# A change to a kernel

A Trainium2 kernel in Tile. Each change is traced through the code before it is run; then its result is given, and at the end why.

## The inputs

From the reference program:

~~~python
D_MODEL = 1024
BATCH = 1
SEQ = 128
DEPTH = 1
DEC_BATCH = 1
DEC_SEQ = 512
PAST_LEN = 128
GRID_W = 64
D_HYENA = 1024
N_HEADS = 16
HEAD_DIM = 64
D_ATTN = N_HEADS * HEAD_DIM
WIN_ROWS_MAX = 8
WIN_COLS = 16
FILTER_EMB = 33
FILTER_BANDS = (FILTER_EMB - 1) // 2
FILTER_HIDDEN = 64
DECAY_TARGET = 1e-2
FAST_DECAY_PCT = 0.3
SLOW_DECAY_PCT = 1.5
MIN_DECAY = math.log(DECAY_TARGET) / SLOW_DECAY_PCT
MAX_DECAY = math.log(DECAY_TARGET) / FAST_DECAY_PCT
DECAY_SHIFT = 0.05
LN_EPS = 1e-5
ALPHA = (2.0 * DEPTH) ** 0.25
BETA = (8.0 * DEPTH) ** -0.25
D_IN = 4 * D_HYENA + 4 * D_ATTN + 2 * D_MODEL
NEG_INF = -1e30
kernel_name = "hyena_natten_gated_deepnorm_step"
_drawn_inputs = setup_inputs
def setup_inputs(seed: int = 0) -> dict:
    key = jax.random.key(seed)
    ks = jax.random.split(key, 24)
    def nrm(k, shape, s):
        return jax.random.normal(k, shape, jnp.float32) * s
    return {
        "x_prompt": nrm(ks[0], (BATCH, SEQ, D_MODEL), 1.0),
        "x_sample": nrm(ks[1], (DEC_BATCH, DEC_SEQ, D_MODEL), 1.0),
        "c": nrm(ks[2], (DEC_BATCH, D_MODEL), 1.0),
        "cache_k": nrm(ks[3], (DEC_BATCH, DEPTH, PAST_LEN, N_HEADS, HEAD_DIM), 1.0),
        "cache_v": nrm(ks[4], (DEC_BATCH, DEPTH, PAST_LEN, N_HEADS, HEAD_DIM), 1.0),
        "c_ctx": nrm(ks[5], (D_MODEL,), 1.0),
        "w_ada": nrm(ks[6], (DEPTH, D_MODEL, 3 * D_MODEL), 0.5 * D_MODEL ** -0.5),
        "b_ada": nrm(ks[7], (DEPTH, 3 * D_MODEL), 0.02),
        "w_in": nrm(ks[8], (DEPTH, D_MODEL, D_IN), D_MODEL ** -0.5),
        "conv_w": nrm(ks[9], (DEPTH, 3, 3 * D_HYENA), 0.5),
        "conv_b": nrm(ks[10], (DEPTH, 3 * D_HYENA), 0.02),
        "filt_w1": nrm(ks[11], (DEPTH, FILTER_EMB, FILTER_HIDDEN), FILTER_EMB ** -0.5),
        "filt_b1": nrm(ks[12], (DEPTH, FILTER_HIDDEN), 0.1),
        "filt_w2": nrm(ks[13], (DEPTH, FILTER_HIDDEN, FILTER_HIDDEN), FILTER_HIDDEN ** -0.5),
        "filt_b2": nrm(ks[14], (DEPTH, FILTER_HIDDEN), 0.1),
        "filt_w3": nrm(ks[15], (DEPTH, FILTER_HIDDEN, 2 * D_HYENA), 0.1 * FILTER_HIDDEN ** -0.5),
        "filt_freq": 1.0 + nrm(ks[16], (DEPTH, 2, FILTER_HIDDEN), 0.1),
        "hyena_d": nrm(ks[17], (DEPTH, D_HYENA), 0.5),
        "rpb": nrm(ks[18], (DEPTH, N_HEADS, 2 * WIN_ROWS_MAX - 1, 2 * WIN_COLS - 1), 0.1),
        "w_bh": nrm(ks[19], (DEPTH, D_HYENA, D_MODEL), BETA * D_HYENA ** -0.5),
        "w_ba": nrm(ks[20], (DEPTH, D_ATTN, D_MODEL), BETA * D_ATTN ** -0.5),
        "w_out": nrm(ks[21], (DEPTH, D_MODEL, D_MODEL), BETA * D_MODEL ** -0.5),
        "ln_g": 1.0 + nrm(ks[22], (DEPTH, D_MODEL), 0.01),
        "ln_b": nrm(ks[23], (DEPTH, D_MODEL), 0.01),
    }
def setup_inputs(seed=0):
    import zlib
    import numpy as np
    out = dict(_drawn_inputs(seed))
    spreads = {}
    factors = {'c': 2.863,
     'cache_k': 8.0,
     'cache_v': 8.0,
     'conv_w': 3.017,
     'conv_b': 8.0,
     'filt_w1': 4.364,
     'filt_b1': 8.0,
     'filt_w2': 4.569,
     'filt_b2': 8.0,
     'filt_w3': 4.2,
     'filt_freq': 8.0,
     'hyena_d': 4.01,
     'rpb': 8.0,
     'w_bh': 3.058,
     'w_ba': 4.928,
     'w_out': 2.879,
     'ln_g': 5.65,
     'ln_b': 5.817}
    for name, (base, spread) in spreads.items():
        noise = np.random.default_rng([zlib.crc32(name.encode()), seed]).standard_normal(out[name].shape)
        drawn = base * np.exp(spread * noise) if base else spread * noise
        out[name] = __import__('jax').numpy.asarray(drawn.astype(out[name].dtype))
    for name, factor in factors.items():
        out[name] = (out[name] * factor).astype(out[name].dtype)
    return out
~~~

## The kernel

This version passes the check below. Parts that the changes do not touch are left out, as marked.

~~~python
import math
from contextlib import ExitStack
import numpy as np
import concourse.bass as bass
import concourse.tile as tile
from concourse import mybir
from concourse._compat import with_exitstack
F32 = mybir.dt.float32
F32R = mybir.dt.float32r
AF = mybir.ActivationFunctionType
ALU = mybir.AluOpType
PSUM = bass.MemoryType.PSUM
D = 1024
LP = 128
LS = 512
NK = 8
NT = 640
HALF = 320
PC = 0
SC = 128
# ... lines 21 to 26 left out
BIG = 1e30
T_Q, T_K, T_V, T_GA, T_MH, T_MA, T_BH, T_BA, T_WO = 32, 40, 48, 56, 64, 72, 80, 88, 96
# ... lines 29 to 35 left out
TWIN = ((0, 320), (320, 704), (320, 704), (704, 1024))
@with_exitstack
def tile_hyena_natten_step(ctx: ExitStack, tc: tile.TileContext, a, o):
    nc = tc.nc
    P = 128
    def f(ap):
        return ap.bitcast(F32)
# ... lines 43 to 48 left out
    def load_to(dst, src):
        ins = nc.sync.dma_start(dst, src)
        last[:] = [ins]
        if pinned[0]:
            tc.keep_in_program_order(ins)
    def weave(main, side, n_main, n_side):
        done, taken = 0, 0
        for _ in main:
            done += 1
            while taken * n_main < done * n_side:
                if next(side, StopIteration) is StopIteration:
                    break
                taken += 1
        for _ in side:
            pass
    def now(gen):
        while True:
            try:
                next(gen)
            except StopIteration as end:
                return end.value
    left, right = ctx.enter_context(ExitStack()), ctx.enter_context(ExitStack())
    const = left.enter_context(tc.tile_pool(name="const", bufs=1))
    wp = left.enter_context(tc.tile_pool(name="wp", bufs=2))
    yhp = left.enter_context(tc.tile_pool(name="yhp", bufs=1))
    hp = right.enter_context(tc.tile_pool(name="hp", bufs=1, side="right"))
    ps_mm = ctx.enter_context(tc.tile_pool(name="ps_mm", bufs=4, space=PSUM))
    ps_ax = ctx.enter_context(tc.tile_pool(name="ps_ax", bufs=4, space=PSUM))
    def aux(name):
        return ps_ax.tile([P, 512], F32, tag="aux", name=name)
    def acc(name):
        return ps_mm.tile([P, 512], F32, tag="mm", name=name)
    def split(dst_h, dst_l, src, eng=None):
        hi = nc.scalar.activation(dst_h, src, AF.Copy)
        return hi, (eng or nc.vector).tensor_tensor(dst_l, src, f(dst_h), op=ALU.subtract)
    def row(pool, tag, name, dt=F32, bufs=NK + 1, n=NT):
        return pool.tile([P, NT + 4 if tag == "yh" else NT], dt, tag=tag, bufs=bufs, name=name)[:, :n]
    out = {"x0": {}}
    dram = ctx.enter_context(tc.tile_pool(name="dram", bufs=1, space=bass.MemoryType.DRAM))
    yh_d, ya_d, mh_d, ma_d, yu_d = (dram.tile([NK, P, NT], F32, tag=t, name=t) for t in ("yh_d", "ya_d", "mh_d", "ma_d", "yu_d"))
    v_d = dram.tile([4, P, 1280], F32, tag="v_d", name="v_d")
    tok_d = dram.tile([16, P, NT], F32, tag="tok_d", name="tok_d")
    def load_pack(i):
        pack = const.tile([P, sum(n for _, n in PACKS[i])], F32, tag=f"pack{i}", name=f"pack{i}")
        load_to(pack[:], a[f"pack{i}"])
        c0 = 0
        for name, n in PACKS[i]:
            out[name] = pack[:, c0 : c0 + n]
            c0 += n
    load_pack(0)
    cc, sel = out["cc"], out["sel"]
    bss = const.tile([P, 2, NK], F32, tag="bss", name="bss")
    hH = hp.tile([P, NK, NT], F32R, tag="hH", name="hH")
    hL = hp.tile([P, NK, NT], F32R, tag="hL", name="hL")
    st = const.tile([P, NK, 32], F32, tag="st", name="st")
    early, raws, banks = {}, {}, {}
    def wraw(i):
        raws[i] = wp.tile([P, 1024], F32, tag="raw", name=f"raw{i}")
        load_to(raws[i][:], a["wall"][i])
    def wtile(i, eng=None, dst=None, width=P):
        if i in early:
            return early.pop(i)
        if i not in raws:
            wraw(i)
        if dst is None:
            wh = wp.tile([P, 1024], F32R, tag="wh", name=f"wh{i}")
            wl = wp.tile([P, 1024], F32R, tag="wl", bufs=3, name=f"wl{i}")
            dst = [wh[:]], [wl[:]]
        raw, n = raws.pop(i), 1024 // len(dst[0])
        if eng == "dma":
            (wh,), (wl,) = dst
            nc.scalar.activation(wl, raw[:], AF.Copy, scale=-1.0)
            nc.gpsimd.dma_start(wl, a["wall"][i], accum_op=ALU.add)
            nc.scalar.activation(wh, raw[:], AF.Copy)
        else:
            for j, (wh, wl) in enumerate(zip(*dst)):
                split(wh, wl, raw[:, n * j : n * j + n], eng)
        return [[w[c // n][:, c % n : c % n + width] for c in range(0, 1024, width)] for w in dst]
    def mm3(out, lh, ll, rh, rl, start=True, stop=True):
        nc.tensor.matmul(out, lh, rh, start=start, stop=False, skip_group_check=True)
        nc.tensor.matmul(out, lh, rl, start=False, stop=False, skip_group_check=True)
        nc.tensor.matmul(out, ll, rh, start=False, stop=stop, skip_group_check=True)
    def bank(i, ps_pair=None):
        return ps_pair or [acc(f"mm{i}_{hf}") for hf in range(2)]
    def accumulate(ps, w, k, xh, xl, lead=(0, 1, 2)):
        passes = (w[0], xh), (w[0], xl), (w[1], xh)
        for i in lead:
            wt, x = passes[i]
            for hf in range(2):
                nc.tensor.matmul(
                    ps[hf][:, :HALF], wt[k], x[:, hf * HALF : (hf + 1) * HALF],
                    start=(i == 0 and k == 0), stop=(i == lead[2] and k == NK - 1), skip_group_check=True,
                )
    def proj(i, xh=None, xl=None, eng=None, dst=None):
        if i in banks:
            return banks.pop(i)
        w = wtile(i, eng, dst)
        ps = bank(i)
        for k in range(NK):
            accumulate(ps, w, k, xh[k] if xh else hH[:, k], xl[k] if xl else hL[:, k])
            if k < NK - 1:
                yield
        return ps
# ... lines 152 to 154 left out
    hw = hy.enter_context(tc.tile_pool(name="hw", bufs=1, side="right"))
    hwa_stack = ctx.enter_context(ExitStack())
    hwa = hwa_stack.enter_context(tc.tile_pool(name="hwa", bufs=1))
    def temp(tag, name, bufs=1):
# ... lines 159 to 163 left out
    def sin_layer(n, fs, w, src, dst):
        ar = temp("e", f"arg{n}")[:n]
        kr = temp("plus", f"turns{n}")[:n]
        ps = [aux(f"ps_f{n}{hf}") for hf in range(2)]
# ... lines 168 to 216 left out
        def begin(i, dst=None, ps_pair=None):
# ... lines 218 to 223 left out
        spare = const.tile([P, 1], F32, tag="spare", name="spare")
# ... lines 225 to 277 left out
                w9 = hw.tile([P, 2, 1024], F32R, tag="X", name="w9")
# ... lines 279 to 291 left out
        raw = out["dft"]
# ... lines 293 to 296 left out
        for nd, src in ((ndH, dftH), (ndL, dftL)):
# ... lines 298 to 350 left out
        s2 = src(2)
# ... lines 352 to 379 left out
        pp = aux(f"fp{q}")
# ... lines 381 to 401 left out
        lo, hi = yield from proj(i, eng="dma")
# ... lines 403 to 414 left out
    CS = (slice(0, HALF), slice(HALF, NT))
    def gate(th, p, one=1.0):
        nc.vector.scalar_tensor_tensor(th, th, one, p[:, :HALF], op0=ALU.add, op1=ALU.mult)
    def gate_tile(i, dst, eng=None):
        ps = yield from proj(i, eng=eng)
        for p, cs in zip(ps, CS):
            nc.scalar.activation(dst[:, cs], p[:, :HALF], AF.Tanh, scale=0.5)
            gate(dst[:, cs], p)
# ... lines 423 to 460 left out
        X = hw.tile([P, 10, 256], F32, tag="X", name=f"X{q}")
# ... lines 462 to 481 left out
        pp = aux(f"p_X{q}")
# ... lines 483 to 555 left out
    def values(m, home=None):
        w = [wtile(T_V + 2 * m + i, "dma", width=256) for i in range(2)]
        ps = [acc(f"v{m}_{i}") for i in range(2)]
        def passes(k):
            wh, wl = w[k // 4][0][k % 4], w[k // 4][1][k % 4]
            return ((hH, wh, k == 0, False), (hL, wh, False, False), (hH, wl, False, k == NK - 1))
        for half in range(2):
            ks = range(4 * half, 4 * half + 4)
            for k in ks:
                for x, wk, first, last in passes(k):
                    for t in range(4):
                        nc.tensor.matmul(
                            ps[t // 2][:, t % 2 * 256 : t % 2 * 256 + 256], x[:, k, P * t : P * t + P], wk,
                            start=first and t % 2 == 0, stop=last, skip_group_check=True,
                        )
                yield
            if half:
                parts = [ps[0][:], ps[1][:]]
            else:
                pe = acc(f"ve{m}")
            for k in ks:
                for x, wk, first, last in passes(k):
                    nc.tensor.matmul(pe[:, :256], x[:, k, P * 4 :], wk, start=first, stop=last, skip_group_check=True)
            yield
        if home is None:
            v = out[f"v{m}"] = slot(m, "v", f"v{m}")
            for c, p in ((0, parts[0]), (512, parts[1]), (1024, pe[:, :256])):
                nc.scalar.activation(v[:, c : c + p.shape[-1]], p, AF.Copy)
        else:
            for i, p in enumerate(parts):
                v = hwa.tile([P, NG + 1], F32, tag="cv", bufs=2, name=f"v{m}_{i}")
                nc.scalar.activation(v[:, :512], p, AF.Copy)
                nc.scalar.activation(v[:, 512:640], pe[:, 128 * i : 128 * i + 128], AF.Copy)
                nc.sync.dma_start(home[m][:, 512 * i : 512 * i + 512], v[:, :512])
                nc.sync.dma_start(home[m][:, 1024 + 128 * i : 1152 + 128 * i], v[:, 512:640])
                if i == 0:
                    nc.sync.dma_start(o["new_v"][:, m * 256 : m * 256 + 256], v[:, :256])
            yield
            return
        nc.sync.dma_start(o["new_v"][:, m * 256 : m * 256 + 256], v[:, :256])
        yield
# ... lines 597 to 601 left out
    SUMS = ("t2", "t3", "t1", "t4")
    def token_sums(r):
# ... lines 604 to 609 left out
        def keep(name, t):
            at_ = 4 * SUMS.index(name) + 2 * r
            hi, lo = (row(yhp, "yh", f"{name}{r}{i}", F32R) for i in range(2))
# ... lines 613 to 615 left out
        nc.vector.tensor_tensor(a_, part(hH, 0, 1), part(hL, 0, 1), op=ALU.add)
        yield
        nc.vector.tensor_tensor(b_, part(hH, 0, 0), a_, op=ALU.subtract)
        nc.vector.tensor_tensor(b_, b_, part(hL, 0, 0), op=ALU.add)
# ... lines 620 to 622 left out
        nc.vector.tensor_tensor(a_, part(hH, 1, 1), a_, op=ALU.subtract)
        nc.vector.tensor_tensor(a_, a_, part(hL, 1, 1), op=ALU.add)
# ... lines 625 to 631 left out
        step(b_, 1, 0, ALU.subtract)
# ... lines 633 to 635 left out
    def braid(x, y):
        gens = [x, y]
        while gens:
            for g in list(gens):
                if next(g, StopIteration) is StopIteration:
# ... lines 641 to 643 left out
    def chain(*gens):
        for g in gens:
            yield from g
    with tc.manual_schedule(engines={mybir.EngineType.PE, mybir.EngineType.DVE, mybir.EngineType.Activation}):
        prologue()
    tc.keep_in_program_order(last[0])
    head = quarter_head(0)
    next(head)
    dft_consts()
    weave(head, filter_spectrum(0), 2 + NK, N_FILTER)
    pinned[0] = False
    sums = chain(token_sums(0), token_sums(1))
    def along(main, side, every):
        for i, _ in enumerate(main):
            if i % every == 0:
                next(side, None)
            yield
    for q in range(3):
        weave(along(chain(quarter_head(q + 1), quarter_tail(q), values((2, 3, 1)[q], v_d)), sums, 6),
              chain(long_conv(q), braid(long_conv_back(q), filter_spectrum(q + 1))), 6 * NK + N_VALUES, N_CONV + N_BACK + N_FILTER)
    ident = out["ident"]
    def rows(h):
        return slice(64 * h, 64 * h + 64)
    def blk(b, n):
        return slice(LP + 64 * b, LP + 64 * (b + n))
    PS_ = slice(PC, PC + LP)
    SLOT = dict(q=NT, ql=NT, k=896, kl=896, v=5 * 256)
    def slot(j, tag, name, dt=F32):
        pool = out["slots_l" if j % 2 == 0 else "slots_q" if tag[0] == "q" else "slots_r"]
        return pool.tile([P, SLOT[tag]], dt, tag=tag, name=name)
    def whole(t):
# ... lines 675 to 681 stand in the diff
        parts = (
            ((slice(256, 576), slice(0, HALF)),) if hf else
            ((slice(0, 128), slice(0, 128)), (slice(128, 256), slice(192, 320)), (slice(576, NT), B7))
# ... lines 685 to 700 stand in the diff
        parts = (
            ((slice(128, 192), whole, src[:, :64]), (slice(320, 832), heads_of, two(src[:, 64:HALF]))) if hf else
            ((slice(704, 768), whole, src[:, B7]), (slice(0, 128), whole, src[:, B01]), (KP, whole, src[:, PS_]))
        )
        for cs, shape, x in parts:
            nc.scalar.activation(shape(k[:, cs]), x, AF.Copy, scale=sign)
        if not hf:
# ... lines 708 to 723 stand in the diff
        yield from quarter_tail(3)
# ... lines 725 to 734 stand in the diff
    def attention_setup():
        nonlocal at, sp, tp
        hy.close()
        sp = ac.enter_context(tc.tile_pool(name="sp", bufs=1, side="right"))
        tp = left.enter_context(tc.tile_pool(name="tp", bufs=1))
# ... lines 740 to 759 stand in the diff
        load_to(tm[:], a["bias"][hd])
        return tm
    def score(dst, j, qs, ks):
        q, ql, k, kl = (out[f"{t}{j}"] for t in ("q", "ql", "k", "kl"))
        for i, (x, y) in enumerate(((q, k), (ql, k), (q, kl))):
            for h in range(2):
                nc.tensor.matmul(dst[h], x[rows(h), qs], y[rows(h), ks], start=i == 0, stop=i == 2, skip_group_check=True)
    def scores(j, b, s):
# ... lines 768 to 808 stand in the diff
        nc.tensor.matmul(dst, lhs, rhs, start=start, stop=stop, skip_group_check=True)
    head = {}
    def block_scores(n, s):
        j, b = divmod(n, 4)
        if b == 0:
            cv = at.tile([P, P], F32, tag="cacheV", bufs=2, name=f"cv{j}")
            load_to(cv[:], a["cv"][:, j * P : j * P + P])
# ... lines 816 to 852 stand in the diff
            for h in range(2):
                lhs = head[j]["cv"][:, rows(h)] if t is None else val(j, t, h)
                pvm(o_[rows(h)], lhs, head[j]["t", b][h][:, i * P : i * P + P], i == 0, i == 2)
        gated(j, o_, *((slice(192 + P * b, 320 + P * b),) if b < 3 else (slice(576, NT), B7)))
    def prompt_values(j, o_):
        for h in range(2):
            pvm(o_[rows(h)], val(j, 0, h), head[j]["t", 2][h][:, 384:], True, True)
        gated(j, o_, PS_)
    def tiled(i):
        ns = [n for n in (2 * i, 2 * i + 1) if n < 4 * NK]
        ss = {n: [aux(f"s{n}_{h}") for h in range(2)] for n in ns} or {0: [aux(f"ov{i}_{h}") for h in range(2)]}
        spare = [t[:, 384:] for n, pair in ss.items() if n % 4 or not ns for t in pair]
        for n in ns:
            block_scores(n, ss[n])
        for n in (2 * i - 4, 2 * i - 3):
            if n >= 0:
                block_values(n, spare.pop(0))
        j, b = divmod(2 * i - 4, 4)
        if b == 2 and j >= 0:
            if not spare:
# ... lines 873 to 885 stand in the diff
            yield
            if 0 < i < 17:
                turned(i)
# ... lines 889 to 896 stand in the diff
            return lambda i, k: tok[name][i][k // 2][:, HALF * (k % 2) : HALF * (k % 2) + HALF]
        i0, j = int(name[1]) - 1, int(name[2]) - 1
        return lambda i, k: (hH, hL)[i][:, 4 * i0 + k, CS[j]]
# ... lines 900 to 995 stand in the diff
            return slot(0, ("q", "ql", "k", "kl")[i], f"yhs{i}", F32R)[:, :NT]
        return row(yhp, "yh", f"yhs{i}", F32R)[:] if i < 13 else row(tp, "tr", f"yhs{i}", F32R, 4)[:]
    yhH, yhL, yraw = [], [], {}
    def yh_raw(n):
        if n not in (4, 5):
            if n % 2 == 0:
                out["stage"] = slot(0, "v", f"yhraw{n}")
            yraw[n] = out["stage"][:, NT * (n % 2) : NT * (n % 2) + NT]
        else:
            yraw[n] = slot(1, ("q", "ql")[n % 2], f"yhraw{n}")[:]
        load_to(yraw[n], yh_d[n])
    def yh_split(n):
# ... lines 1008 to 1047 stand in the diff
        yh_split(n)
        if n in (3, 4):
            yh_raw(n + 3)
    mp = tail.enter_context(tc.tile_pool(name="mp", bufs=1, side="right"))
    lp = left.enter_context(tc.tile_pool(name="lp", bufs=1))
    yaHs, yaLs = (hp.tile([P, NK, NT], F32R, tag=t, name=f"ya_{t}") for t in ("hH", "hL"))
    yaH, yaL = ([t[:, n] for n in range(NK)] for t in (yaHs, yaLs))
    gbc = lp.tile([P, 2, D], F32, tag="gbc", name="gbc")
    def gate_rows():
        for k in range(NK):
            raw = slot(k % 2, "v", f"gate{k}")[:, :D]
            load_to(raw, a["wgate"][k])
            yield
            for c in range(2):
                s_ = st[:, k, c : c + 1]
                if k == 0:
                    ins = nc.vector.tensor_scalar_mul(gbc[:, c], raw, s_)
                else:
                    ins = nc.vector.scalar_tensor_tensor(gbc[:, c], raw, s_, gbc[:, c], op0=ALU.mult, op1=ALU.add)
                if c == 0:
                    tc.keep_in_program_order(ins)
    wo = {}
    def wo_row(t, i, n):
        return lp.tile([P, D], F32R, tag=f"{t}{i}", name=f"{t}{i}_{n}")[:]
    def out_weight(k):
        raw = wp.tile([P, D], F32, tag="raw", name=f"wo{k}")
        load_to(raw[:], a["wall"][T_WO + k])
        if k < 4:
            wh, wl = (wo_row(t, k, T_WO + k) for t in ("woh", "wol"))
        else:
            if k < 6:
                wh = slot(k - 4, "v", f"woh{k}", F32R)[:, :D]
            else:
                wh = wp.tile([P, D], F32R, tag="wh", name=f"woh{k}")[:]
            if k == 5:
                wl = wp.tile([P, D], F32R, tag="raw", name="wol5")[:]
            else:
                wl = wp.tile([P, D], F32R, tag="wl", bufs=3, name=f"wol{k}")[:]
        wo[k] = wh, wl
        split(wh, wl, raw[:])
    def mixed(src, n, tag, bufs):
        th = row(mp, tag, f"{tag}{n}", bufs=bufs)
        load_to(th[:], src[n])
        return th
    side = gate_rows()
    mhs = []
    for n in range(NK):
        ps = now(proj(T_BH + n, yhH, yhL, dst=[[wo_row(t, 0, T_BH + n)] for t in ("woh", "wol")] if n == 2 else None))
        wraw(T_BH + n + 2)
        th = mixed(mh_d, n, "mh", NK)
        mhs.append(th)
        for p, cs in zip(ps, CS):
            gate(th[:, cs], p)
        raw = slot(1, ("q", "ql")[n % 2], f"yaraw{n}")
# ... lines 1102 to 1107 left out
    def gate_bias():
        quarter = lp.tile([P, 1], F32R, tag="quarter", name="quarter")
        nc.scalar.activation(quarter[:], eps[:], AF.Copy, scale=0.0, bias=0.25)
        b0 = wp.tile([P, D], F32, tag="raw", name="b0")
        load_to(b0[:], a["rows"][0:1].to_broadcast([P, D]))
        for c in range(2):
            for c0, n in ((0, 384), (384, 384), (768, 256)):
                cs = slice(c0, c0 + n)
                gt = out["slots_r"].tile([P, 2, 384], F32R, tag="kl" if (c0 // 384 + c) % 2 else "k", name="gt")
# ... lines 1117 to 1122 left out
    for n in range(NK):
        ps = now(proj(T_BA + n, yaH, yaL))
        if n < NK - 2:
            wraw(T_BA + n + 2)
        th = mixed(ma_d, n, "ma", 3)
        for p, cs in zip(ps, CS):
# ... lines 1129 to 1142 left out
        c0 = PC if t == 0 else SC + (t - 1) * P
# ... lines 1144 to 1148 left out
        for part in parts:
# ... lines 1150 to 1166 left out
        for i, (src, c, n) in enumerate(ps):
# ... lines 1168 to 1175 left out
        ins = nc.vector.reciprocal(mv[:, 2:3], mv[:, 2:3])
# ... lines 1177 to 1195 left out
        ps = out_tile(t, ((0, 512), (512, 256), (768, 256)) if t == 4 else ())
# ... lines 1197 to 1224 left out
        for i, fn in enumerate((np.cos, np.sin)):
# ... lines 1226 to 1238 left out
    return np.roll(t.reshape(8, 8, 8, 1024).transpose(1, 0, 2, 3), 1, axis=0).reshape(512, 1024)
# ... lines 1240 to 1249 left out
    wall = np.concatenate(
        [ktiles(w_in[:, : 48 * 128]), w_v, ktiles(w_in[:, 56 * 128 :]), ktiles(g["w_bh"][0]), ktiles(g["w_ba"][0]), g["w_out"][0].reshape(8, 128, 1024)], axis=0)
# ... lines 1252 to 1262 left out
    bias = np.full((16, 128, 1024), -BIG, np.float32)
# ... lines 1264 to 1267 left out
    spans = (
        (0, 24, 64, np.maximum(qc - 8, 0)), (320, 16, 0, qc), (576, 16, 128, qc - 16), (832, 24, 0, 8 + np.minimum(qc - 8, 0)),
    )
    for c, w, b0, lo in spans:
# ... lines 1272 to 1281 left out
        wall=wall, convw=convw, hyd=g["hyena_d"][0].reshape(8, 128).T,
        fw1=g["filt_w1"][0], fw2=np.concatenate([w2, w2], axis=1), fw3=np.concatenate([w3, w3], axis=0),
        fs1=np.stack([b1, fr[0]], axis=1), fs2=np.concatenate([fs2, fs2], axis=0),
        bias=bias, ck=ck, cv=g["cache_v"][0, 0].reshape(128, 1024),
# ... lines 1286 to 1288 left out
    for i, parts in enumerate(PACKS):
        pack, c0 = np.zeros((128, sum(n for _, n in parts)), np.float32), 0
# ... lines 1291 to 1313 left out
~~~

## The check

Each version is built for the chip and then run in the instruction-level simulator with its race detector on. The run must end, and the outputs must be finite and agree with the reference within bounds. A version can fail by a data race, a semaphore race, a deadlock, NaN or inf, wrong values, a read of memory that it has not written, or a refusal by the build. The simulator fills memory that was never written with NaN and refuses most reads of bytes that still belong to an earlier tile. Tile gives a tile its slot at its first write; tiles of one tag take their slots in the order in which the code first writes them, while other ready work may be reordered; a deadlock over slots is found when the kernel is built. The race detector takes semaphore waits and drains, with what follows from them, as order. Queue order serves between TensorE's matmuls and transposes, except in the row-tile case below; on another engine it does not order a compute instruction's write after an earlier compute instruction's read, whatever the distance. It also counts as data races, when nothing orders them, two engines on one PSUM bank and 32-partition quadrant, reads included; two matmuls from different row tiles of one tiling mode into one bank and quadrant; and two Pool instructions in which different Q7 cores both read or both write the same 16 partitions, the cores being counted from each operand's start partition. A wait on an engine's compute instruction covers its earlier compute instructions. Most reads of SBUF or PSUM bytes last written under another tensor's name are refused, padding included.

## Change 1, to the kernel above

~~~diff
--- before.py
+++ after.py
@@ -675,7 +675,9 @@
         return t
     def heads_of(t):
         return two(t)[:, :, :P]
-    def q_half(j, hf, src):
+    def at_once(fn):
+        fn()
+    def q_half(j, hf, src, then=at_once):
         if f"q{j}" not in out:
             out[f"q{j}"], out[f"ql{j}"] = [slot(j, t, f"{t}{j}", F32R) for t in ("q", "ql")]
         q, ql = out[f"q{j}"], out[f"ql{j}"]
@@ -685,16 +687,18 @@
         )
         for cs, ss in parts:
             nc.scalar.activation(q[:, cs], src[:, ss], AF.Copy, scale=0.125)
-        for cs, ss in parts:
-            nc.vector.scalar_tensor_tensor(ql[:, cs], src[:, ss], 0.125, f(q[:, cs]), op0=ALU.mult, op1=ALU.subtract)
+        def lows():
+            for cs, ss in parts:
+                nc.vector.scalar_tensor_tensor(ql[:, cs], src[:, ss], 0.125, f(q[:, cs]), op0=ALU.mult, op1=ALU.subtract)
+        then(lows)
     def queries(j):
-        for hf, p in enumerate((yield from proj(T_Q + j))):
+        for hf, p in enumerate((yield from proj(T_Q + j, eng="dma"))):
             q_half(j, hf, p[:, :HALF])
         yield
     def cached_keys(j):
         raw = out[f"ck{j}"] = const.tile([P, 196], F32, tag="pack1", name=f"ck{j}")[:, :P]
         load_to(raw, a["ck"][j])
-    def k_half(j, hf, src, sign=1.0):
+    def k_half(j, hf, src, sign=1.0, then=at_once):
         if f"k{j}" not in out:
             out[f"k{j}"], out[f"kl{j}"] = [slot(j, t, f"{t}{j}", F32R) for t in ("k", "kl")]
         k, kl = out[f"k{j}"], out[f"kl{j}"]
@@ -708,16 +712,18 @@
             kp = const.tile([P, P], F32, tag="kp", name=f"kp{j}")[:]
             nc.scalar.activation(kp, src[:, PS_], AF.Copy, scale=sign)
             nc.sync.dma_start(o["new_kT"][j], kp)
-        for cs, shape, x in parts:
-            nc.vector.scalar_tensor_tensor(shape(kl[:, cs]), x, sign, f(shape(k[:, cs])), op0=ALU.mult, op1=ALU.subtract)
-        if not hf:
             raw = out[f"ck{j}"]
             nc.scalar.activation(heads_of(k[:, 192:704]), raw.unsqueeze(1).to_broadcast([P, 2, P]), AF.Copy)
-            for cs in (slice(192, 320), slice(448, 576)):
-                nc.vector.tensor_tensor(kl[:, cs], raw, f(k[:, cs]), op=ALU.subtract)
+        def lows():
+            for cs, shape, x in parts:
+                nc.vector.scalar_tensor_tensor(shape(kl[:, cs]), x, sign, f(shape(k[:, cs])), op0=ALU.mult, op1=ALU.subtract)
+            if not hf:
+                for cs in (slice(192, 320), slice(448, 576)):
+                    nc.vector.tensor_tensor(kl[:, cs], raw, f(k[:, cs]), op=ALU.subtract)
+        then(lows)
     def keys(j):
         cached_keys(j)
-        for hf, p in enumerate((yield from proj(T_K + j))):
+        for hf, p in enumerate((yield from proj(T_K + j, eng="dma"))):
             k_half(j, hf, p[:, :HALF])
         yield
     def hand_over():
@@ -725,10 +731,21 @@
         hwa_stack.close()
         out["slots_l"] = left.enter_context(tc.tile_pool(name="slots_l", bufs=1))
         out["slots_q"] = left.enter_context(tc.tile_pool(name="slots_q", bufs=1))
-        yield from chain(queries(0), keys(0), values(0), queries(1))
+        yield from chain(values(0), queries(0), keys(0))
         out["slots_r"] = left.enter_context(tc.tile_pool(name="slots_r", bufs=1))
+        yield from chain(queries(1), keys(1))
         reload_values(1)
-        yield from keys(1)
+        wraw(T_GA)
+        wraw(T_GA + 1)
+        load_pair(0)
+        yield from gate_a(0)
+        load_pair(1)
+        for g in range(AHEAD):
+            if g == 1:
+                sum1(0)
+            high(g)
+            low(g)
+        yield from gate_a(1)
     tail = ctx.enter_context(ExitStack())
     ac = ctx.enter_context(ExitStack())
     edges, biases = {}, {}
@@ -740,20 +757,34 @@
         homes = iter([(tp, "tr", 4)] * 4 + [(sp, "tr", 3)] * 3 + [(yhp, "yh", NK + 1)])
         at = ac.enter_context(tc.tile_pool(name="at", bufs=1, side="right"))
         for name in SUMS:
+            if name == "t1":
+                biases[0] = [bias_tile(h) for h in range(2)]
             for r in range(2):
                 for i in range(2):
                     pool, tag, bufs = (yhp, "yh", NK + 1) if r == 0 else next(homes)
                     t = row(pool, tag, f"{name}_{r}{i}", F32R, bufs)
                     tok[name][i].append(t)
                     load_to(f(t), tok_d[4 * SUMS.index(name) + 2 * r + i])
-            yield
-        biases[0] = [bias_tile(h) for h in range(2)]
+        spare.append(sp.tile([P, HALF], F32, tag="yu", name="yu")[:])
         for b, c in ((0, 0), (3, 320)):
             for h in range(2):
                 edges[b, h] = at.tile([P, 384], F32, tag=f"edge{b}{h}", name=f"edge{b}{h}")
                 nc.gpsimd.memset(edges[b, h][:, c : c + 64], 0.0)
         yield
     at = sp = tp = None
+    queue, time = [], [0]
+    spare = [f(t[:, k, HALF:]) for t in (hH, hL) for k in range(4)]
+    def later(fn, n=1):
+        queue.append((time[0] + n, fn))
+    def tick():
+        time[0] += 1
+        due = [fn for t, fn in queue if t <= time[0]]
+        queue[:] = [x for x in queue if x[0] > time[0]]
+        for fn in due:
+            fn()
+    def drain():
+        while queue:
+            tick()
     tok = {t: [[], []] for t in SUMS}
     def bias_tile(hd):
         tm = at.tile([P, 1024], F32, tag="tm", bufs=4, name=f"tm{hd}")
@@ -768,41 +799,78 @@
         lo, hi = KWIN[b]
         score([t[:, : hi - lo] for t in s], j, blk(2 * b, 2), slice(lo, hi))
     LIVE = (slice(64, 384), slice(0, 384), slice(0, 384), slice(0, 320))
-    def probs(j, b, s, tm):
-        lo, hi = TWIN[b]
-        res = []
-        for h in range(2):
-            p = edges[b, h] if b in (0, 3) else at.tile([P, 384], F32, tag="p", bufs=5, name=f"p{j}_{h}_{b}")
-            pv = p[:, LIVE[b]]
-            sm = at.tile([P, 3], F32, tag="sm", bufs=8, name=f"sm{j}_{h}_{b}")
-            ins = nc.vector.tensor_tensor_reduce(
-                pv, s[h][:, : hi - lo], tm[h][:, lo:hi], -1.0, 3.0e38, ALU.add, ALU.min, accum_out=sm[:, 0:1]
-            )
-            if j < 2 and h == 0:
-                tc.keep_in_program_order(ins)
-            nc.scalar.activation(pv, pv, AF.Exp, scale=-1.0, bias=sm[:, 0:1], accum_out=sm[:, 1:2])
-            nc.vector.reciprocal(sm[:, 2:3], sm[:, 1:2])
-            nc.gpsimd.tensor_scalar_mul(pv, pv, sm[:, 2:3])
-            res.append(p)
-        return res
+    def probs(ns, ss):
+        sm = at.tile([P, 3, 6], F32, tag="sm", bufs=3, name=f"sm{ns[0]}")
+        todo = []
+        for i, n in enumerate(ns):
+            j, b = divmod(n, 4)
+            lo, hi = TWIN[b]
+            ps = [
+                edges[b, h] if b in (0, 3) else at.tile([P, 384], F32, tag="p", bufs=4, name=f"p{j}_{h}_{b}") for h in range(2)
+            ]
+            head[j][b] = ps
+            todo += [(ps[h][:, LIVE[b]], ss[n][h][:, : hi - lo], head[j]["tm"][h][:, lo:hi], 2 * i + h) for h in range(2)]
+        j, b = divmod(ns[0], 4)
+        pp = at.tile([P, 2, P], F32, tag="pp", bufs=2, name=f"pp{j}") if b == 0 else None
+        head[j].setdefault("pp", pp)
+        def reduced(part):
+            def run():
+                for pv, s_, t_, c in part:
+                    nc.vector.tensor_tensor_reduce(
+                        pv, s_, t_, -1.0, 3.0e38, ALU.add, ALU.min, accum_out=sm[:, 0, c : c + 1]
+                    )
+            return run
+        def powers(part):
+            def run():
+                for pv, _, _, c in part:
+                    nc.scalar.activation(
+                        pv, pv, AF.Exp, scale=-1.0, bias=sm[:, 0, c : c + 1], accum_out=sm[:, 1, c : c + 1]
+                    )
+            return run
+        def prompt(stage):
+            def run():
+                for h in range(2):
+                    s_, c = ss[ns[0]][h][:, 384:512], 4 + h
+                    if stage == 0:
+                        nc.vector.tensor_reduce(sm[:, 0, c : c + 1], s_, axis=mybir.AxisListType.X, op=ALU.max, negate=True)
+                    else:
+                        nc.scalar.activation(
+                            pp[:, h], s_, AF.Exp, scale=1.0, bias=sm[:, 0, c : c + 1], accum_out=sm[:, 1, c : c + 1]
+                        )
+            return run
+        def scaled():
+            n = 6 if b == 0 else 4
+            nc.vector.reciprocal(sm[:, 2, :n], sm[:, 1, :n])
+            for pv, _, _, c in todo:
+                nc.gpsimd.tensor_scalar_mul(pv, pv, sm[:, 2, c : c + 1])
+            for h in range(2 if b == 0 else 0):
+                nc.gpsimd.tensor_scalar_mul(pp[:, h], pp[:, h], sm[:, 2, 4 + h : 5 + h])
+        later(reduced(todo[:2]))
+        later(powers(todo[:2]), 2)
+        later(reduced(todo[2:]), 2)
+        if b == 0:
+            later(prompt(0), 2)
+            later(prompt(1), 3)
+        later(powers(todo[2:]), 3)
+        later(scaled, 5)
     CHUNKS = (
         ((2, 128), (1, 0), (None, 256)),
         ((2, 0), (3, 256), (None, 128)),
         ((3, 0), (4, 256), (None, 128)),
         ((4, 128), (1, 256), (None, 0)),
     )
-    def transposed(j, b, ps, pp=None):
+    def transposed(j, b, ps, pp, delay):
         res = []
+        def copied(ptS, pt, n):
+            later(lambda: nc.scalar.activation(ptS[:, :n], pt[:, :n], AF.Copy), delay)
         for h in range(2):
             pt = aux(f"pt{j}_{h}_{b}")
             for i, (_, c) in enumerate(CHUNKS[b]):
                 nc.tensor.transpose(pt[:, i * P : i * P + P], ps[h][:, c : c + P], ident)
-            n = 384
             if pp is not None:
                 nc.tensor.transpose(pt[:, 384:], pp[:, h], ident)
-                n = 512
             ptS = at.tile([P, 512], F32, tag="pts", bufs=4, name=f"pts{j}_{h}_{b}")
-            nc.scalar.activation(ptS[:, :n], pt[:, :n], AF.Copy)
+            copied(ptS, pt, 384 if pp is None else 512)
             res.append(ptS)
         return res
     def pvm(dst, lhs, rhs, start, stop):
@@ -816,37 +884,19 @@
             head[j] = dict(cv=cv, tm=biases.pop(j))
             score([t[:, 384:512] for t in s], j, slice(0, LP), KP)
         scores(j, b, s)
-    def block_probs(n, s):
-        j, b = divmod(n, 4)
-        st_ = head[j]
-        if b == 0:
-            pp = st_["pp"] = at.tile([P, 2, P], F32, tag="p", bufs=5, name=f"pp{j}")
-            sm = at.tile([P, 3, 2], F32, tag="smp", bufs=2, name=f"smp{j}")
-            for h in range(2):
-                nc.vector.tensor_reduce(
-                    sm[:, 0, h : h + 1], s[h][:, 384:512], axis=mybir.AxisListType.X, op=ALU.max, negate=True
-                )
-                nc.scalar.activation(
-                    pp[:, h], s[h][:, 384:512], AF.Exp, scale=1.0, bias=sm[:, 0, h : h + 1], accum_out=sm[:, 1, h : h + 1]
-                )
-        st_[b] = probs(j, b, s, st_["tm"])
-        if b == 0:
-            nc.vector.reciprocal(sm[:, 2], sm[:, 1])
-            for h in range(2):
-                nc.gpsimd.tensor_scalar_mul(pp[:, h], pp[:, h], sm[:, 2, h : h + 1])
-        if b == 1 and j + 1 < NK:
-            biases[j + 1] = [bias_tile(2 * j + 2 + h) for h in range(2)]
     def val(j, t, h):
         c = 256 * t + P * (j % 2) + 64 * h
         return out[f"v{j // 2}"][:, c : c + 64]
     def gated(j, o_, *spans):
-        yo = tp.tile([P, P], F32, tag="yo", bufs=3, name=f"yo{j}")
-        c0 = 0
-        for cols in spans:
-            n = cols.stop - cols.start
-            nc.vector.tensor_tensor(yo[:, c0 : c0 + n], out[f"sg{j}"][:, cols], o_[:, c0 : c0 + n], op=ALU.mult)
-            (nc.scalar if j == 7 else nc.sync).dma_start(ya_d[j][:, cols], yo[:, c0 : c0 + n])
-            c0 += n
+        def run():
+            yo = tp.tile([P, P], F32, tag="yo", bufs=3, name=f"yo{j}")
+            c0 = 0
+            for cols in spans:
+                n = cols.stop - cols.start
+                nc.vector.tensor_tensor(yo[:, c0 : c0 + n], out[f"sg{j}"][:, cols], o_[:, c0 : c0 + n], op=ALU.mult)
+                (nc.scalar if j == 7 else nc.sync).dma_start(ya_d[j][:, cols], yo[:, c0 : c0 + n])
+                c0 += n
+        later(run, 3)
     def block_values(n, o_):
         j, b = divmod(n, 4)
         for i, (t, _) in enumerate(CHUNKS[b]):
@@ -873,13 +923,15 @@
                 spare.append(aux(f"op{j}")[:, 384:])
             prompt_values(j, spare.pop(0))
             del head[j]
-        for n in ns:
-            block_probs(n, ss[n])
+        if ns:
+            probs(ns, ss)
+            if ns[0] % 4 == 0 and ns[0] // 4 + 1 < NK:
+                biases[ns[0] // 4 + 1] = [bias_tile(2 * (ns[0] // 4) + 2 + h) for h in range(2)]
     def turned(i):
         for n in (2 * i - 2, 2 * i - 1):
             j, b = divmod(n, 4)
             st_ = head[j]
-            st_["t", b] = transposed(j, b, st_[b], st_["pp"] if b == 2 else None)
+            st_["t", b] = transposed(j, b, st_[b], st_["pp"] if b == 2 else None, 1 + n % 2)
     def attend(j):
         for i in range(2 * j, 2 * j + 2 if j < 7 else 2 * j + 4):
             tiled(i)
@@ -889,8 +941,8 @@
                 yield
     N_ATT = 4
     def gate_a(j):
-        out[f"sg{j}"] = sg = at.tile([P, NT], F32, tag="sg", bufs=2, name=f"sg{j}") if j else row(yhp, "yh", "sg0")
-        yield from gate_tile(T_GA + j, sg[:])
+        out[f"sg{j}"] = sg = at.tile([P, NT], F32, tag="sg", bufs=2, name=f"sg{j}")
+        yield from gate_tile(T_GA + j, sg[:], "dma")
         yield
     def operand(name):
         if name in tok:
@@ -900,96 +952,129 @@
     ORDER = ("b11", "t2", "t3", "t1", "b21", "t4", "b22")
     RING = ("wh", "wl", "wl", "wh", "wl")
     SIGN = (1.0, -1.0)
-    made = {}
-    def prepared(i0, i1):
+    AHEAD = 4
+    made, sums_, rings = {}, {}, {}
+    def load_pair(p):
+        if p >= len(pairs):
+            return
+        i0, i1 = pairs[p]
         wall = a["wall"]
-        for i in (i0, i1):
-            wraw(i)
-        ra, rb = raws.pop(i0), raws.pop(i1)
+        ra = wp.tile([P, 1024], F32, tag="raw", name=f"ra{p}")
+        rb = sp.tile([P, 1024], F32, tag="rb", bufs=2, name=f"rb{p}")
+        s2 = sp.tile([P, 512], F32, tag="s", bufs=3, name=f"s2_{p}")[:]
+        load_to(ra[:], wall[i0])
+        load_to(rb[:], wall[i1])
+        load_to(s2, wall[i0][:, :512])
         a11, a12, s3, a22 = (r[:, 512 * h : 512 * h + 512] for r in (ra, rb) for h in range(2))
+        nc.gpsimd.dma_start(s2, wall[i1][:, :512], accum_op=ALU.add)
         nc.gpsimd.dma_start(s3, wall[i1][:, 512:], accum_op=ALU.add)
-        s1, s2 = (sp.tile([P, 512], F32, tag="s", bufs=2, name=f"s{j}_{i0}")[:] for j in (1, 2))
-        load_to(s2, wall[i0][:, :512])
-        nc.gpsimd.dma_start(s2, wall[i1][:, :512], accum_op=ALU.add)
-        src = {0: a11, 1: s1, 2: s2, 3: s3, 4: a12, 5: a22, 6: s1}
+        sums_[p] = [a11, None, s2, s3, a12, a22, None]
+    def sum1(p):
+        s_ = sums_[p]
+        s_[1] = s_[6] = sp.tile([P, 512], F32, tag="s", bufs=3, name=f"s1_{p}")[:]
+        nc.vector.tensor_tensor(s_[1], s_[2], s_[5], op=ALU.add)
+    def sum6(p):
+        s_ = sums_[p]
+        nc.vector.tensor_tensor(s_[6], s_[4], s_[6], op=ALU.add)
+    def high(g):
+        if g < 7 * len(pairs):
+            tag = RING[g % 5]
+            made[g] = wp.tile([P, 2, 512], F32R, tag=tag, bufs=2 if tag == "wh" else 3, name=f"wb{g}")
+            nc.scalar.activation(made[g][:, 0], sums_[g // 7][g % 7], AF.Copy)
+    def low(g):
+        if g < 7 * len(pairs):
+            nc.vector.tensor_tensor(made[g][:, 1], sums_[g // 7][g % 7], f(made[g][:, 0]), op=ALU.subtract)
+    def ring(name, *ids):
+        n = rings[name] = rings.get(name, -1) + 1
+        return spare[ids[n % len(ids)]]
+    def new_c():
+        return ring("c", 1, 2, 3, 4)
+    def pair_tile(p, use):
+        ps = {}
+        def post(j, dst):
+            if j == 0:
+                ps["u"] = ring("u", 0)
+                nc.scalar.activation(ps["u"], dst, AF.Copy)
+            elif j == 1:
+                nc.vector.tensor_tensor(ps["u"], ps["u"], dst, op=ALU.subtract)
+            elif j == 4:
+                use(0, 0, dst)
+            else:
+                c = ps["c"] = ps["c"] if j == 3 else new_c()
+                nc.vector.tensor_tensor(c, dst, c if j == 3 else ps["u"], op=ALU.add)
+                if j != 2:
+                    later(lambda: use(*{3: (1, 1), 5: (1, 0), 6: (0, 1)}[j], c))
         for j in range(7):
-            if j == 1:
-                nc.vector.tensor_tensor(s1, s2, a22, op=ALU.add)
-            elif j == 3:
-                nc.vector.tensor_tensor(s1, a12, s1, op=ALU.add)
-            n = len(made)
-            w = made[i0, j] = wp.tile([P, 2, 512], F32R, tag=RING[n % 5], bufs=2 if RING[n % 5] == "wh" else 3, name=f"wb{i0}_{j}")
-            split(w[:, 0], w[:, 1], src[j])
-            yield
-    coming = None
-    def halfrow(tag, bufs, name):
-        return sp.tile([P, HALF], F32, tag=tag, bufs=bufs, name=name)[:]
-    def pair_tile(i0, i1, use):
-        while (i0, 0) not in made:
-            next(coming)
-        for _ in range(4 if i0 == pairs[0][0] else 0):
-            next(coming)
-        ps = {}
-        for j in range(7):
+            g = 7 * p + j
             if j < 4:
-                ps["xyvz"[j]] = acc(f"sp{i0}_{j}")[:, :HALF]
+                ps["xyvz"[j]] = acc(f"sp{p}_{j}")[:, :HALF]
             dst, x = ps["xyvzxvz"[j]], operand(ORDER[j])
             for k in range(4):
-                wh, wl = (made[i0, j][:, i, P * k : P * k + P] for i in range(2))
+                wh, wl = (made[g][:, i, P * k : P * k + P] for i in range(2))
                 for i, (wk, xi) in enumerate(((wh, 0), (wh, 1), (wl, 0))):
                     nc.tensor.matmul(
                         dst, wk, x(xi, k), start=j < 4 and k == 0 and i == 0, stop=k == 3 and i == 2, skip_group_check=True,
                     )
                 if k == 1:
+                    tick()
+                    t = g + AHEAD + 1
+                    if t < 7 * len(pairs) and t % 7 in (1, 6):
+                        (sum1 if t % 7 == 1 else sum6)(t // 7)
+                    high(g + AHEAD)
                     yield
-            if j == 0:
-                u = halfrow("u", 1, f"u{i0}")
-                nc.scalar.activation(u, dst, AF.Copy)
-            elif j == 1:
-                nc.vector.tensor_tensor(u, u, dst, op=ALU.subtract)
-            elif j == 4:
-                use(0, 0, dst)
-            else:
-                if j != 3:
-                    c = halfrow("c", 4, f"c{j}_{i0}")
-                nc.vector.tensor_tensor(c, dst, c if j == 3 else u, op=ALU.add)
-                if j != 2:
-                    use(*{3: (1, 1), 5: (1, 0), 6: (0, 1)}[j], c)
-            next(coming, None)
-            yield
-    def queries_keys(j):
+            tick()
+            low(g + AHEAD)
+            later(lambda j=j, dst=dst: post(j, dst))
+            if j == 3:
+                load_pair(p + 2)
+            yield
+    def queries_keys(p, j):
         cached_keys(j)
-        return pair_tile(T_Q + j, T_K + j, lambda i, hf, src: k_half(j, hf, src, -1.0) if i else q_half(j, hf, src))
-    def gates_a(j):
+        return pair_tile(p, lambda i, hf, src: k_half(j, hf, src, -1.0, later) if i else q_half(j, hf, src, later))
+    def gates_a(p, j):
         def use(i, hf, src):
-            if (i, hf) == (1, 1):
-                for n in (j, j + 1):
-                    out[f"sg{n}"] = at.tile([P, NT], F32, tag="sg", bufs=2, name=f"sg{n}")
+            if f"sg{j + i}" not in out:
+                out[f"sg{j + i}"] = at.tile([P, NT], F32, tag="sg", bufs=2, name=f"sg{j + i}")
             sg = out[f"sg{j + i}"][:, CS[hf]]
             nc.scalar.activation(sg, src, AF.Tanh, scale=0.5)
-            gate(sg, src, SIGN[i])
-        return pair_tile(T_GA + j, T_GA + j + 1, use)
-    def mix(m):
-        t0, dst = (T_MH, mh_d) if m < 4 else (T_MA, ma_d)
-        n0 = 2 * (m % 4)
+            later(lambda: gate(sg, src, SIGN[i]))
+        return pair_tile(p, use)
+    def mix(p, m):
+        dst, n0 = mh_d if m < 4 else ma_d, 2 * (m % 4)
         def use(i, hf, src):
-            th = halfrow("c", 4, f"th{m}") if hf == i == 0 else src
+            th = new_c() if hf == i == 0 else src
             nc.scalar.activation(th, src, AF.Tanh, scale=0.5 * SIGN[i])
             nc.scalar.dma_start(dst[n0 + i][:, CS[hf]], th)
-        return pair_tile(t0 + n0, t0 + n0 + 1, use)
-    def gates_h(m):
+        return pair_tile(p, use)
+    def gates_h(p, m):
         yu = {}
-        for i, hf in ((1, 1), (0, 0), (1, 0), (0, 1)):
-            yu[i, hf] = halfrow("yu", 3, f"yur{m}{i}{hf}")
+        def fetch(i, hf):
+            yu[i, hf] = ring("yu", 6, 7, 8)
             load_to(yu[i, hf], yu_d[2 * m + i][:, CS[hf]])
         def use(i, hf, src):
-            th = halfrow("th", 2, f"th{m}{i}{hf}")
+            th, y = spare[5], new_c() if hf == i == 0 else src
             nc.scalar.activation(th, src, AF.Tanh, scale=0.5)
-            gate(th, src, SIGN[i])
-            nc.vector.tensor_tensor(th, th, yu[i, hf], op=ALU.mult)
-            nc.gpsimd.dma_start(yh_d[2 * m + i][:, CS[hf]], th)
-        return pair_tile(24 + 2 * m, 25 + 2 * m, use)
+            def rest():
+                nc.vector.scalar_tensor_tensor(y, th, SIGN[i], src, op0=ALU.add, op1=ALU.mult)
+                nc.vector.tensor_tensor(y, y, yu[i, hf], op=ALU.mult)
+                nc.gpsimd.dma_start(yh_d[2 * m + i][:, CS[hf]], y)
+                if (i, hf) == (1, 1):
+                    fetch(0, 1)
+            later(rest)
+        for i, hf in ((1, 1), (0, 0), (1, 0)):
+            fetch(i, hf)
+        return pair_tile(p, use)
     N_PAIR = 14
+    HEADS = ("h0 m0", "q2 h1 m1", "q3 m2 a2", "q4 h2 m3", "q5 m4 a4", "q6 h3 m5", "q7 a6", "m6 m7")
+    MAKE = dict(a=gates_a, h=gates_h, q=queries_keys, m=mix)
+    def tiles_of(item):
+        n = int(item[1:])
+        return {
+            "a": (T_GA + n, T_GA + n + 1), "h": (24 + 2 * n, 25 + 2 * n), "q": (T_Q + n, T_K + n),
+            "m": ((T_MH if n < 4 else T_MA) + 2 * (n % 4), (T_MH if n < 4 else T_MA) + 2 * (n % 4) + 1),
+        }[item[0]]
+    items = [item for h in HEADS for item in h.split()]
+    pairs = [tiles_of(item) for item in items]
     weave(hand_over(), chain(long_conv(3), long_conv_back(3), attention_setup()), 4 * NK + N_VALUES, N_CONV + N_BACK + 1)
     def yh_home(i):
         if i < 4:
@@ -1008,40 +1093,35 @@
         yhH.append(yh_home(2 * n))
         yhL.append(yh_home(2 * n + 1))
         split(yhH[n], yhL[n], yraw[n])
-    def last_pair(main):
-        for i, _ in enumerate(main):
-            if i == 0:
-                for n in range(2):
-                    yh_raw(n)
-                    yh_split(n)
-            elif i == 5:
-                wraw(T_BH)
-                yh_raw(2)
-                yh_raw(3)
-                wraw(T_BH + 1)
-            yield
-    HEADS = ("a0 h0", "q2 h1 m0", "q3 m1 a2", "q4 h2 m2", "q5 m3 a4", "q6 h3 m4", "q7 m5 a6", "m6 m7")
-    MAKE = dict(a=gates_a, h=gates_h, q=queries_keys, m=mix)
-    def tiles_of(item):
-        n = int(item[1:])
-        return {
-            "a": (T_GA + n, T_GA + n + 1), "h": (24 + 2 * n, 25 + 2 * n), "q": (T_Q + n, T_K + n),
-            "m": ((T_MH if n < 4 else T_MA) + 2 * (n % 4), (T_MH if n < 4 else T_MA) + 2 * (n % 4) + 1),
-        }[item[0]]
-    pairs = [tiles_of(item) for h in HEADS for item in h.split()]
-    coming = chain(*(prepared(*p) for p in pairs))
     def mains(j):
         if j in (3, 5):
             reload_values((j + 1) // 2)
-        items = HEADS[j].split()
-        for item in items:
-            made_by = MAKE[item[0]](int(item[1:]))
-            yield from last_pair(made_by) if item == "m7" else made_by
-    with tc.manual_schedule(engines={mybir.EngineType.PE}):
+        p = sum(len(h.split()) for h in HEADS[:j])
+        for item in HEADS[j].split():
+            yield from MAKE[item[0]](p, int(item[1:]))
+            p += 1
+    with tc.manual_schedule(engines={mybir.EngineType.PE, mybir.EngineType.DVE, mybir.EngineType.Activation}):
         for j in range(8):
-            weave(mains(j), attend(j), N_PAIR * len(HEADS[j].split()), N_ATT if j < 7 else N_ATT + 3)
+            side, n_main, n_side = attend(j), N_PAIR * len(HEADS[j].split()), N_ATT if j < 7 else N_ATT + 3
+            done = taken = 0
+            for _ in mains(j):
+                done += 1
+                while taken * n_main < done * n_side:
+                    if next(side, StopIteration) is StopIteration:
+                        break
+                    taken += 1
+            for _ in side:
+                drain()
+        drain()
     ac.close()
     pinned[0] = True
+    for n in range(2):
+        yh_raw(n)
+        yh_split(n)
+    wraw(T_BH)
+    yh_raw(2)
+    yh_raw(3)
+    wraw(T_BH + 1)
     for n in range(4, 6):
         yh_raw(n)
     for n in range(2, NK):
~~~

### Trace

1. The hunks, in diff order.
   - `q_half`/`k_half`: the low-part DVE work moves into `lows`, passed to `then` (run at once, or `later`). The cached-key copy into `k[:, 192:704]` moves ahead of the lows.
   - `queries`/`keys`: weights now come by `eng="dma"`.
   - `hand_over`: order becomes values(0), queries(0), keys(0), `slots_r`, queries(1), keys(1). Then `wraw` of 56 and 57, `load_pair(0)`, `gate_a(0)`, `load_pair(1)`, four `high`/`low`, `gate_a(1)`. Tags `raw`, `rb`, `s`, `wh`, `wl`, `mm`, `sg`.
   - `attention_setup`: one yield instead of several; bias tiles earlier; a `yu` tile appended to `spare`.
   - `queue`, `later`, `tick`, `drain`, and `spare`, eight 320-column pieces of hH and hL.
   - `probs`, `transposed`, `gated`, `tiled`, `turned`: deferred stages; `sm` [P,3,6], `p` bufs 4, `pp` bufs 2.
   - `gate_a`: both `sg` tiles from `at`, eng "dma".
   - `load_pair`, `sum1`, `sum6`, `high`, `low`, `pair_tile`: weights prepared four tiles ahead in RING tags `wh`, `wl`.
   - `queries_keys`, `gates_a`, `mix`, `gates_h`: deferred uses, scratch in `spare`.
   - Main loop: manual schedule now covers PE, DVE and Activation; the yh preparation moves after `ac.close()`.

2. Does `hand_over` reach `load_pair(0)` before `sp` exists? The side is `chain(long_conv(3), long_conv_back(3), attention_setup())` with n_side = N_CONV + N_BACK + 1, and `attention_setup` now has a single yield, matching the +1. n_main = 4*NK + N_VALUES. queries and keys give seven yields in `proj` plus one, so NK each; if the tail yields 2*NK, as the loop's 6*NK for a head and a tail suggests, the boundary falls at the end of keys(0), before queries(1), keys(1) and `load_pair(0)`. The yields of `quarter_tail` stand in left-out lines. At least 16 further main steps precede the first use of `sp`, in which the weave would finish nothing more only if the count were short; nothing printed shows that.

3. Is `spare` free when first written? It is `f(t[:, k, HALF:])` for k = 0 to 3. `operand` reads `(hH, hL)[i][:, 4 * i0 + k, CS[j]]` for b11 (k 0-3, columns 0-319), b21 (4-7, 0-319) and b22 (4-7, 320-639). Block b12 is never an operand in ORDER, and it is exactly the spare. The last full readers, `gate_a(0)` and `gate_a(1)`, are emitted earlier, so the later writes carry tracked write-after-read edges on the same tensor. Index 8 is the `yu` tile. Closed.

4. The `raw` tag in `hand_over`, bufs 2. First writes in order: raw56, raw57, ra0, ra1. ra0's load waits for raw56's readers, the two ACT copies in `wtile(56, "dma")`. These read raw56 and write wl56 and wh56, and need nothing from ra0. The Pool accumulate into `s2` may wait on the sync queue behind ra0, but the release of raw56 depends only on ACT copies, not on the Pool DMA. ra1 waits for raw57, read in `gate_a(1)`; the four `high` calls use pair 0 only, that is ra0, rb0 and the `s` tiles s2_0 and s1_0. No cycle through `raw` itself.

5. The `wh` and `wl` tags across `hand_over`. `wp` has bufs 2, and `wh` uses it: `wh = wp.tile([P, 1024], F32R, tag="wh", ...)`. `high` writes `made[g] = wp.tile([P, 2, 512], F32R, tag=tag, bufs=2 if tag == "wh" else 3, ...)` with `RING = ("wh", "wl", "wl", "wh", "wl")`. By hand for g = 0 to 3: made0 is `wh`, made1 `wl`, made2 `wl`, made3 `wh`. The statement order is gate_a(0), load_pair(1), the loop over g, then `yield from gate_a(1)`.
   - `wh` first writes: wh56 (gate_a(0)), made0, made3, wh57 (gate_a(1)).
   - `wl` first writes: wl56, made1, made2, wl57, then made4.
   With three `wl` slots, wl57 takes the one wl56 leaves. With two `wh` slots, made0 and made3 hold both when wh57 comes to be written.

6. Question: does `gate_a(1)` really need a `wh` slot? It calls `gate_tile(T_GA + j, sg[:], "dma")`, then `proj(57, eng="dma")` and `wtile(57, "dma", None)`. `early` or `banks` would have to hold 57, or a `dst` be given, to avoid it, but `wraw(T_GA + 1)` has just loaded raw57, which `wtile` pops only when `early` does not hold 57. `dst` is None, so wh57 is made.

7. Who frees made0 or made3? Their only readers are `made[g][:, i, P * k : P * k + P]` in the matmuls of `pair_tile` with p = 0, at j = 0 and j = 3, in the main loop, after `hand_over`. `low` reads them too but completes early. So wh57 cannot be written until the j = 0 matmuls of pair 0 have run.

8. Could those matmuls run ahead of `gate_a(1)`? Their destination is `acc("sp0_0")`, tag `mm`, bufs 4. `gate_a(1)` takes `mm57_0` and `mm57_1` of the same tag in `bank(57)`, and they are written first by `wt[k]` from wh57, earlier in the code. Tiles of one tag are first written in code order, so sp0_0's first write must follow those of mm57_0 and mm57_1.
   - wh57 waits for made0's release.
   - made0's release waits for the matmuls into sp0_0.
   - sp0_0 waits in tag order behind mm57_0.
   - mm57_0 waits for wh57.
   The circle closes. Freeing made3 instead needs j = 3, later still and with the same `mm` tag. Reordering of other ready work gives no exit, since every link is a data dependence or the order of a tag.

9. The remaining places briefly. In steady state made5 (`wh`) is written in j = 1, when made0 is finished, and made8 in j = 4, after made3, so the ring alone is consistent. `sum6` at t % 7 == 6 overwrites s1 after `low` of index 1 has read it. The `p` tag has four buffers; edges serve b = 0 and 3, two p per block. The Pool scalings work on SBUF only, which respects the Trainium skill's rule that GpSimd never touches PSUM. `scaled` is queued at 5, while a transpose in `turned` reads the tiles an iteration later; whether it is always drained by then depends on the weave pace, and this comes after the stall above.

10. Weighing: steps 5 to 8 give a circular wait over `wh` and `mm` slots, certain on every schedule and met while slots are assigned during the build, before any simulated value. The softer doubts, the yield counts in left-out lines and the deferral distances, come later. The forecast is a deadlock at `gate_a(1)`'s high weight tile.

Verdict before the run: it deadlocks (chance of passing: 6 in 100).

### Result

The version deadlocked.

~~~text
DeadlockException: Deadlock detected!
Tile v2_6081 (needed by I-6082, InstDMACopy from kernel.py::50) is waiting for a slot of tag 'v' of pool 'slots_l' (bufs=1); all of that tag's slots are held by v0_3889.
Tile rb2_4609 (needed by I-4612, InstDMACopy from kernel.py::50) is waiting for a slot of tag 'rb' of pool 'sp' (bufs=2); all of that tag's slots are held by rb0_4333, rb1_4401.
Tile tm4_4920 (needed by I-4921, InstDMACopy from kernel.py::50) is waiting for a slot of tag 'tm' of pool 'at' (bufs=4); all of that tag's slots are held by tm0_4108, tm1_4110, tm2_4524, tm3_4526.
Tile ck3_5480 (needed by I-5481, InstDMACopy from kernel.py::50) is waiting for a slot of tag 'pack1' of pool 'const' (bufs=1); all of that tag's slots are held by ck2_4868.
Tile cv2_5496 (needed by I-5497, InstDMACopy from kernel.py::50) is waiting for a slot of tag 'cacheV' of pool 'at' (bufs=2); all of that tag's slots are held by cv0_4500, cv1_4884.
Tile v3_7297 (needed by I-7298, InstDMACopy from kernel.py::50) is waiting for a slot of tag 'v' of pool 'slots_r' (bufs=1); all of that tag's slots are held by v1_4326.
Tile ra1_4400 (needed by I-4403, InstDMACopy from kernel.py::50) is waiting for a slot of tag 'raw' of pool 'wp' (bufs=2); all of that tag's slots are held by ra0_4332, raw57_4330.
Tile wh57_4423 (needed by I-4427, InstActivation from kernel.py::122) is waiting for a slot of tag 'wh' of pool 'wp' (bufs=2); all of that tag's slots are held by wb0_4408, wb3_4419.
Tile wb4_4494 (needed by I-4495, InstActivation from kernel.py::983) is waiting for a slot of tag 'wl' of pool 'wp' (bufs=3); all of that tag's slots are held by wb1_4413, wb2_4416, wl57_4424.
If the tiles on a line above must be live at the same time, raise bufs= for their tag or give some of them another tag.
  line 1385, in kernel: with tile.TileContext(nc, schedule_with_timeline_sim=True) as tc:
~~~

## Trying a fix

Steps 5 to 8 found this fault: the message's wh57_4423 is wh57, and its holders wb0_4408 and wb3_4419 are made0 and made3. A repair can leave one of the two `wh` slots to wh57; made3, needed last, can follow `gate_a(1)`.

~~~diff
--- before.py
+++ after.py
@@ -741,5 +741,5 @@
         yield from gate_a(0)
         load_pair(1)
-        for g in range(AHEAD):
+        for g in range(AHEAD - 1):
             if g == 1:
                 sum1(0)
@@ -747,4 +747,6 @@
             low(g)
         yield from gate_a(1)
+        high(AHEAD - 1)
+        low(AHEAD - 1)
     tail = ctx.enter_context(ExitStack())
     ac = ctx.enter_context(ExitStack())
~~~

The `wh` order becomes wh56, made0, wh57, made3. wh57 takes wh56's slot, and made3 takes wh57's once `gate_a(1)` has multiplied. raw57 and wl57 are then released, so ra1 and made4 can follow. made5 still waits only for made0. The other lines of the message look like consequences. The risk left is a second fault hidden so far: deferred stages against the weave, space, or left-out lines. Chance of passing: 77 in 100.

The patched version was refused by the build.

~~~text
DOES NOT COMPILE: [INTERNAL_ERROR] [NCC_INLA001] Unhandled exception with message: === BIR verification failed ===
Reason: Instruction output is consumed by FP32r matmult I-224 but is not rounded to FP32r
Instruction: I-4550
Opcode: Activation
Instruction Source: (Activation: I-4550)Source Kernel "kernel:"File "kernel.py",line 999
Output index: 0
Argument AP:
Access Pattern: [[5120,128],[1,320]]
Offset: 320
Memory Location: {hH_85}@SB<0,188384>(128x20480)#Internal DebugInfo: <hH_85||[128, 8, 640]>
[cut]
~~~

### A second try, on top of the first

The deadlock is gone; a fault that it hid shows. The build refuses I-4550 (line 999), an Activation writing 320 columns at offset 320 of hH_85: likely the `u` copy into `spare[0]`. FP32r matmult I-224 reads hH, so an unrounded output there is refused, and `spare = [f(t[:, k, HALF:]) ...]` sends every `u`, `c` and `th` there or into hL. Rounding them would lose their low parts. A repair has to supply plain F32 tiles in equal space: eight more pieces take 10240 bytes. Moving `rb` to tag `raw` returns 8192, and `s` at two buffers 2048. Pair p then leaves its `raw` tiles after g = 7p + 1, so pair p + 1 loads there, before `high` needs it at 7p + 3. In `hand_over`, rb0 waits for raw57, so the early weights follow `gate_a(1)`.

~~~diff
--- before.py
+++ after.py
@@ -740,13 +740,10 @@
         load_pair(0)
         yield from gate_a(0)
-        load_pair(1)
-        for g in range(AHEAD - 1):
+        yield from gate_a(1)
+        for g in range(AHEAD):
             if g == 1:
                 sum1(0)
             high(g)
             low(g)
-        yield from gate_a(1)
-        high(AHEAD - 1)
-        low(AHEAD - 1)
     tail = ctx.enter_context(ExitStack())
     ac = ctx.enter_context(ExitStack())
@@ -768,5 +765,6 @@
                     tok[name][i].append(t)
                     load_to(f(t), tok_d[4 * SUMS.index(name) + 2 * r + i])
-        spare.append(sp.tile([P, HALF], F32, tag="yu", name="yu")[:])
+        for i in range(9):
+            spare.append(sp.tile([P, HALF], F32, tag=f"spare{i}", name=f"spare{i}")[:])
         for b, c in ((0, 0), (3, 320)):
             for h in range(2):
@@ -776,5 +774,5 @@
     at = sp = tp = None
     queue, time = [], [0]
-    spare = [f(t[:, k, HALF:]) for t in (hH, hL) for k in range(4)]
+    spare = []
     def later(fn, n=1):
         queue.append((time[0] + n, fn))
@@ -963,6 +961,6 @@
         wall = a["wall"]
         ra = wp.tile([P, 1024], F32, tag="raw", name=f"ra{p}")
-        rb = sp.tile([P, 1024], F32, tag="rb", bufs=2, name=f"rb{p}")
-        s2 = sp.tile([P, 512], F32, tag="s", bufs=3, name=f"s2_{p}")[:]
+        rb = wp.tile([P, 1024], F32, tag="raw", name=f"rb{p}")
+        s2 = sp.tile([P, 512], F32, tag="s", bufs=2, name=f"s2_{p}")[:]
         load_to(ra[:], wall[i0])
         load_to(rb[:], wall[i1])
@@ -974,5 +972,5 @@
     def sum1(p):
         s_ = sums_[p]
-        s_[1] = s_[6] = sp.tile([P, 512], F32, tag="s", bufs=3, name=f"s1_{p}")[:]
+        s_[1] = s_[6] = sp.tile([P, 512], F32, tag="s", bufs=2, name=f"s1_{p}")[:]
         nc.vector.tensor_tensor(s_[1], s_[2], s_[5], op=ALU.add)
     def sum6(p):
@@ -1028,6 +1026,6 @@
             low(g + AHEAD)
             later(lambda j=j, dst=dst: post(j, dst))
-            if j == 3:
-                load_pair(p + 2)
+            if j == 1:
+                load_pair(p + 1)
             yield
     def queries_keys(p, j):
~~~

No compute instruction of the pairs writes hH or hL any more, and `sp` keeps its total: nine pieces of 1280 bytes and two of 2048 against 15616 before. From pair 1 on, the `raw` and `s` slots of the pairs each have their last reader ahead of the next pair's writer in code order, and in `hand_over` the gates that free raw56 and raw57 need nothing from ra0 or rb0, so no circle should form. The new risk is a miscount in those tag orders, or another late fault in the deferred stages or the left-out lines, since no values have been simulated yet. Chance of passing: 77 in 100.

The patched version passed the check.

The run confirms the build, the slot order and, in the simulator, the values; the patched version was not run on a chip. The patch cures both faults and leaves the deferred stages in place. It gives up the four weight tiles made before `gate_a(1)`, the load two pairs ahead (now one), the third `s` buffer and the scratch in hH and hL. No run tested the `rb`, `s` or load-point edits alone. The printed hunks show no further place to mend.

## Why change 1 failed

Tiles of one tag are first written in code order, which is Tile's rule, so a tile whose slot is held by tiles with later readers waits for those readers. The kernel before the change made its pair weights in `prepared`, which the main loop drove after `hand_over`. In the printed lines, no such tile was then held while `proj` had still to write a `wh` tile for a gate.

The second fault is a rule of the build, given by its own message: a location that an FP32r matmul consumes may not be the output of an Activation that leaves it unrounded. It was applied here although the projection through hH comes earlier in the code than the scratch write, so the free bytes of step 3 were not enough. Before the change the pieces came from `halfrow`, that is from F32 tiles of `sp`, and the rule never met them. Plain F32 tiles give it nothing to refuse, and keep the low parts that `q_half` and `k_half` split off. This refusal too comes from the build, so no program was produced.

On a chip. The build stops while the instructions are being ordered, so no program exists and nothing reaches a chip.

The trace in hindsight. Steps 5 to 8 decided it. Step 4 says "No cycle through `raw` itself"; that stands for the order of the change. Step 3 has the ranges and the order right, since `ORDER` has no b12, but its "Closed" leaves out the dtype: the first try's run refused F32 outputs in hH. Step 9's "the ring alone is consistent" agrees with the last run, which kept `RING` and `AHEAD`. Step 2 rests on left-out yields of `quarter_tail`, and step 8's `mm` link is read from the code. The pacing doubt of step 9 about `scaled` did not show: the patched version passed with that stage unchanged.

To carry over. When tiles are prepared ahead of an older user of the same pool tag, count the slots in first-write order. Where all of them are held when the older user's tile comes to be written, check that the readers of at least one holder can run before that write. When scratch borrows bytes of another tensor, check its dtype and its matmuls as well as the time at which the bytes are free.
